# A change to a kernel

A Trainium2 kernel in raw Bass. Each change is traced through the code before it is run; then its result is given, and at the end why.

## The inputs

From the reference program:

~~~python
D_MODEL = 1024
BATCH = 1
SEQ = 512
DEPTH = 1
DEC_BATCH = 8
DEC_SEQ = 1
PAST_LEN = 4096
PAGE_SIZE = 128
PLE_DIM = 256
N_HEADS = 16
QK_NOPE = 64
QK_ROPE = 32
V_HEAD = 64
Q_LORA = 384
KV_LORA = 256
ROPE_THETA = 10000.0
ATTN_SCALE = (QK_NOPE + QK_ROPE) ** -0.5
Q_BLOCK = 128
C_CONV = 512
CONV_WIDTH = 31
CONV_STATE = CONV_WIDTH - 1
N_GROUPS = 4
EXPERTS_PER_GROUP = 8
N_EXPERTS = N_GROUPS * EXPERTS_PER_GROUP
TOP_K = 2
D_EXPERT = 256
MOE_BLOCK = 128
DN_ALPHA = (2 * DEPTH) ** 0.25
DN_BETA = (8 * DEPTH) ** -0.25
LN_EPS = 1e-5
RMS_EPS = 1e-6
NEG_INF = -1e30
OFF_KV = Q_LORA
OFF_KR = OFF_KV + KV_LORA
OFF_CONV = OFF_KR + QK_ROPE
OFF_GA = OFF_CONV + 2 * C_CONV
OFF_GB = OFF_GA + D_MODEL
D_IN = OFF_GB + D_MODEL
IN_OFFSETS = (OFF_KV, OFF_KR, OFF_CONV, OFF_GA, OFF_GB)
kernel_name = "hybrid_conv_mla_hiermoe_deepnorm_step"
~~~

The reference program's inputs, by name, type and shape:

~~~text
x_prompt: float32 [1, 512, 1024]
x_sample: float32 [8, 1, 1024]
cache_ckv: float32 [1, 320, 128, 256]
cache_krope: float32 [1, 320, 128, 32]
state_conv: float32 [1, 8, 30, 512]
page_table: int32 [8, 32]
p_prompt: float32 [1, 1, 512, 256]
p_sample: float32 [1, 8, 1, 256]
w_in: float32 [1, 1024, 3744]
q_norm_g: float32 [1, 384]
w_uq: float32 [1, 384, 1536]
kv_norm_g: float32 [1, 256]
w_uk: float32 [1, 256, 16, 64]
w_uv: float32 [1, 256, 16, 64]
w_o_attn: float32 [1, 1024, 1024]
w_dw: float32 [1, 31, 512]
b_dw: float32 [1, 512]
conv_ln_g: float32 [1, 512]
conv_ln_b: float32 [1, 512]
w_pw2: float32 [1, 512, 1024]
w_out: float32 [1, 1024, 1024]
ln1_g: float32 [1, 1024]
ln1_b: float32 [1, 1024]
w_group: float32 [1, 1024, 4]
w_router: float32 [1, 1024, 32]
w_gate: float32 [1, 32, 1024, 256]
w_up: float32 [1, 32, 1024, 256]
w_down: float32 [1, 32, 256, 1024]
ln2_g: float32 [1, 1024]
ln2_b: float32 [1, 1024]
w_ple_gate: float32 [1, 1024, 1024]
w_ple_proj: float32 [1, 256, 1024]
ple_norm_g: float32 [1, 1024]
~~~

## The kernel

This version passes the check below. Parts that the changes do not touch are left out, as marked.

~~~python
from contextlib import ExitStack
import numpy as np
import concourse.bass as bass
from concourse import mybir
F32 = mybir.dt.float32
I32 = mybir.dt.int32
U32 = mybir.dt.uint32
ALU = mybir.AluOpType
ACT = mybir.ActivationFunctionType
AX = mybir.AxisListType
P = 128
D = 1024
NPR = 512
NS = 8
T = NPR + NS
TH = T // 2
KD = D // P
QL, KVL, ROPE, NOPE, VH = 384, 256, 32, 64, 64
KQ, KKV = QL // P, KVL // P
HEADS = 16
PAIRS = HEADS // 2
CC = 512
KC = CC // P
CW = 31
NA = KKV + 1 + KQ + 2 * KC
B_CKV, B_KR, B_CQ, B_CA, B_CB = 0, KKV, KKV + 1, KKV + 1 + KQ, KKV + 1 + KQ + KC
PAIRW = KQ * P + 2 * KKV * P
# ... lines 28 to 34 stand in the diff
CAP = 64
EPAIRS = NEXP // 2
# ... lines 37 to 93 left out
assert len(K_STEP) == len(T_STEP) == STEPS and len(V_STEP) == STEPS - 1
TAPS_AT, TAPS_END = 2 * AT["a", B_CKV], 2 * AT["cs", 0] - 2
TAPS_LESS = {("ks", 0): 0.2, ("gb", 0): 0.7, ("gb", 1): 0.1, ("kv", 0): 0.0, **{("gb", j): 0.6 for j in range(2, 8)}}
TAPS_PART = [TAPS_LESS.get(UNITS[q // 2], 1.0) for q in range(TAPS_AT, TAPS_END)]
# ... lines 98 to 104 stand in the diff
R_EARLY = 39
R_EXP, R_EXP2, R_RANK, R_IDX, R_IDS, R_STEPS = 43, 48, 51, 74, 78, 92
# ... lines 107 to 109 left out
SCALE = float((NOPE + ROPE) ** -0.5)
ALPHA = float(2.0 ** 0.25)
PRODUCTS = ["m1", "m6", "m2", "m7", "m5", "m4", "m3"]
# ... lines 113 to 163 left out
VQG, VKG, VBD, VLG, VLB, VDW = 0, 3, 5, 9, 13, 17
# ... lines 165 to 172 left out
A_HT = 12480
# ... lines 174 to 176 left out
A_ACC = A_EXS + KC * NS * CW
# ... lines 178 to 180 left out
A_QS = A_SQ + 5 * T
A_QN = A_QS + 512
# ... lines 183 to 201 stand in the diff
A_KT = A_QT + 8 * NPR
A_V = A_KT + 4 * NPR
# ... lines 204 to 207 left out
assert A_PT + 2 * 2048 <= A_END1
# ... lines 209 to 270 left out
def decoder_layer(nc, a, o):
    ctx = ExitStack()
    with ctx:
        def sb(name, shape, dt=F32):
            return ctx.enter_context(nc.sbuf_tensor(name, shape, dt))
# ... lines 276 to 278 left out
        ps = ctx.enter_context(nc.psum_tensor("ps", [P, 8, 512], F32))
        def at(off, n):
            return arena[:, off:off + n]
# ... lines 282 to 285 left out
        ident, ones, utri, maskw = con[:, CI:CI + P], con[:, C1:C1 + P], con[:, CU:CU + P], con[:, CM:CM + 512]
        xT = at(A_XT, KD * T).rearrange("p (k t) -> p k t", k=KD)
        hT = at(A_HT, NA * T).rearrange("p (b t) -> p b t", b=NA)
# ... lines 289 to 306 left out
        ukt = at(A_UKT, 8 * KVL).rearrange("p (i n) -> p i n", i=8)
        qs = at(A_QS, 512)
# ... lines 309 to 323 stand in the diff
        decay = sb("decay", [P, STEPS])
        rsd = sb("rsd", [P, STEPS])
# ... lines 326 to 332 stand in the diff
        kT = at(A_KT, 4 * NPR).rearrange("p (s x t) -> p s x t", s=2, x=2)
        vv = at(A_V, 2 * NPR).rearrange("p (s j v) -> p s j v", s=2, j=4)
# ... lines 335 to 338 left out
        mx = sb("mx", [P, 2, 4])
# ... lines 340 to 389 left out
        two, upto, before, place, far, near, shift = (route(32) for _ in range(7))
# ... lines 391 to 439 left out
        s_ini = sem("s_ini")
# ... lines 441 to 457 left out
        s_qd = sem("s_qd")
        s_kv = [sem("s_kva"), sem("s_kvb")]
        s_kvp = [sem("s_kvpa"), sem("s_kvpb")]
        s_ks = sem("s_ks")
        s_st = sem("s_st")
# ... lines 463 to 466 left out
        s_td2 = sem("s_td2")
        s_vs = sem("s_vs")
        s_oa = sem("s_oa")
        s_cs = sem("s_cs")
        s_cse = sem("s_cse")
        s_new = sem("s_new")
        s_fin = sem("s_fin")
# ... lines 474 to 496 left out
        s_olt = sem("s_olt")
# ... lines 498 to 565 left out
                self.yd = sem(n + "yd")
        m = Moe("m_")
# ... lines 568 to 573 stand in the diff
                    ready(k)
                for j in range(4):
                    y = nc.tensor.matmul(ps[32 * j:32 * j + NS, bank, 0:D // 4], rows(k),
# ... lines 577 to 586 left out
        def _(sp):
# ... lines 588 to 599 left out
            numbers = [sp.alloc_register(f"sp_page{j}") for j in range(SPN)]
            def step_pages(n):
                sp.load(numbers, pages[0:1, STEPS * n:STEPS * n + SPN])
                for j in range(SPN):
# ... lines 604 to 609 stand in the diff
            step_pages(1)
            for n in range(2, STEPS):
                if n == 8:
# ... lines 613 to 616 left out
                    sp.dma_start(o["ckv"], hT[:, B_CKV:B_CKV + KKV, :]).then_inc(s_out, 16)
                    sp.dma_start(o["krope"], hT[64:96, B_KR, :]).then_inc(s_out, 16)
# ... lines 619 to 639 left out
            sp.wait_ge(s_fin, 1)
# ... lines 641 to 653 left out
            sp.dma_start(x1[0:NS, 4], a["x"][NPR:T]).then_inc(s_xl, 16)
# ... lines 655 to 785 left out
        def _(pe):
            mm = nc.tensor.matmul
            tr = nc.tensor.transpose
# ... lines 789 to 911 left out
            def query_latent():
                pe.wait_ge(s_qa, 3)
                pe.wait_ge(s_qd, 1)
# ... lines 915 to 921 left out
            def latent_turn():
                pe.wait_ge(s_qa, 4)
                for i in range(4):
                    for c in range(KKV):
                        y = tr(ps[:, 4 + i // 2, KVL * (i % 2) + c * P:KVL * (i % 2) + (c + 1) * P],
                               qlt[:, i * KVL + c * P:i * KVL + (c + 1) * P], ident)
                y.then_inc(s_q4, 1)
# ... lines 929 to 948 stand in the diff
                pe.wait_ge(s_ep, n + 1)
                if n == 0:
# ... lines 951 to 957 stand in the diff
                s = n % 2
                pe.wait_ge(s_td2, n + 1)
                if n == 0:
                    pe.wait_ge(s_qa, 3)
# ... lines 962 to 971 stand in the diff
                mm(ps[:, 7, 0:256], qn.rearrange("p i t -> p (i t)")[:, 0:P], qn.rearrange("p i t -> p (i t)"), start=True, stop=True)
# ... lines 973 to 1026 left out
            def scores(p, s, x):
# ... lines 1028 to 1030 left out
                    pe.wait_ge(s_kout, 2 * p + 2)
                pe.wait_ge(s_rout, 2 * hh + 2)
# ... lines 1033 to 1039 stand in the diff
                    for i in tiles:
                        c0 = P if i == 2 else 0
                        y = mm(ps[:, bank, c0:c0 + (i + 1) * P], qT[:, p % 4, x, i * P:(i + 1) * P],
                               kT[:, s, x, 0:(i + 1) * P], start=True, stop=True)
                    y.then_inc(s_s, 1)
            def turn(p, s, x):
                hh = 2 * p + x
                for bank, tiles in ((5, (0, 2)), (7, (1,)), (6, (3,))):
                    pe.wait_ge(s_pr, 4 * hh + {5: 2, 7: 3, 6: 4}[bank])
# ... lines 1049 to 1058 stand in the diff
                        pe.wait_ge(s_ta, 2 * hh)
                        if x == 0:
                            pe.wait_ge(s_ot, p)
                    for i in tiles:
                        c0 = P if i == 2 else 0
                        for j in range(i + 1):
                            y = tr(ps[:, bank, c0 + j * P:c0 + (j + 1) * P],
# ... lines 1066 to 1075 left out
            def own_turn():
                pe.wait_ge(s_nrm, N_NRM)
                unit_out(NU - 2)
                for c in range(KKV):
                    y = tr(ps[0:NS, 2, c * P:(c + 1) * P], hT[:, B_CKV + c, NPR:T], ident)
# ... lines 1081 to 1094 stand in the diff
                           start=True, stop=True)
                y.then_inc(s_cs, 1)
# ... lines 1097 to 1116 stand in the diff
                pe.wait_ge(s_ot, hi)
                if lo == 0:
# ... lines 1119 to 1131 left out
            gen_k(0, 0)
            own_scores(1)
# ... lines 1134 to 1139 stand in the diff
                scores(p, s, 0)
                if p == 0:
# ... lines 1142 to 1167 left out
            def second_block():
                pe.wait_ge(s_wo[1][0], 16)
                pe.wait_ge(s_mx, 4 * HEADS)
# ... lines 1171 to 1174 left out
            def block_pair(i):
                q0, n = 2 * ((i + 1) % 2), i // 2 + 1 + (i % 2)
                wa, wc = wo[q0], wo[q0 + 1]
                def product(name, left, right):
                    bank, at_n = product_bank(i, name), PRODUCTS.index(name)
                    if i == 0 and bank < 4:
                        pe.wait_ge(s_bt, SUM["b0" if bank < 2 else "b1"])
# ... lines 1182 to 1412 left out
            for u, t in enumerate(ORDER2):
# ... lines 1414 to 1418 left out
                if u == 1:
                    narrow(6, lambda k: fbT[:, 1, k, 0:NS], lambda k: plg[k]).then_inc(s_h, 1)
# ... lines 1421 to 1446 left out
        def _(act):
# ... lines 1448 to 1450 left out
            def soft_step(n):
                g = n % 8
                act.wait_ge(s_st, 2 * n + 2)
                if g > 0:
# ... lines 1455 to 1467 stand in the diff
            block_in(1)
            act.wait_ge(s_x[2], 16)
            for b in range(2, 4):
                block_in(b)
            for i in range(NU):
                kind, j = UNITS[i]
                pair = ps[:, banks_of(i):banks_of(i) + 2, 0:TH]
                if i in PAIRED:
# ... lines 1476 to 1479 left out
                    av(half_out(i, 0, 0), ps[:, paired_bank(p, 0), 0:TH], ACT.Copy).then_inc(s_m1, 1)
                if 2 * i == QSUMS:
                    act.wait_ge(s_ss, 1)
                    av(tmph[:, 2], ps[:, 4:6, 0:TH], ACT.Sqrt, bias=eps[:, 0:1], scale=1.0 / QL).then_inc(s_rt, 1)
                if 2 * i == QHEADS:
                    act.wait_ge(s_q1, 1)
                    av(qs, ps[:, 6, :], ACT.Copy).then_inc(s_qa, 1)
                if 2 * i == QLATENT:
                    act.wait_ge(s_q4, 1)
                    av(qlt, ps[:, 4:6, :].rearrange("p a n -> p (a n)"), ACT.Copy).then_inc(s_qa, 1)
# ... lines 1490 to 1504 left out
                elif kind == "a":
                    if j == B_CQ:
                        act.wait_ge(s_ini, N_INI)
                    av(hTh[:, j], pair, ACT.Sigmoid if j >= B_CB else ACT.Copy).then_inc(s_ua, 1)
                elif kind in ("kr", "kv"):
                    av(hTh[:, B_KR], pair, ACT.Copy).then_inc(s_ua, 1)
                elif kind == "ks":
                    av(tmph[:, 1], pair, ACT.Sqrt, bias=eps[:, 0:1], scale=1.0 / KVL).then_inc(s_ua, 1)
                elif kind == "gb":
                    if j == 0:
                        act.wait_ge(s_gl, 2 * KC)
                    av(sigBh[:, j], pair, ACT.Copy).then_inc(s_ua, 1)
                elif kind == "ga":
# ... lines 1518 to 1520 left out
                    av(mixh[:, j], pair, ACT.Copy).then_inc(s_ua, 1)
                elif kind == "cs" and j == 1:
                    av(tmph[:, 1], pair, ACT.Sqrt, bias=eps[:, 1:2], scale=1.0 / CC).then_inc(s_ua, 1)
# ... lines 1524 to 1526 left out
                if 2 * i + 1 == QTURN:
                    act.wait_ge(s_q2, 1)
                    q4 = ps[0:64, 7, :].rearrange("p (i j t) -> p j i t", i=4, j=4)
                    for half in range(2):
                        av(qn[64 * half:64 * half + 64, :, 0:NS].rearrange("p (j i) t -> p j i t", j=2),
                           q4[:, 2 * half:2 * half + 2, :, 24:32], ACT.Copy).then_inc(s_qa, 1)
                if kind == "kv":
                    act.wait_ge(s_ua, TAKEN_ACT[i])
                    av(tmp[64:128, 0], hT[0:64, B_KR], ACT.Copy).then_inc(s_rt, 1)
# ... lines 1536 to 1556 left out
                if (kind, j) == ("cs", 1):
                    for c in range(KC):
                        act.wait_ge(s_ln, 6 + c)
                        av(aT[:, c], aT[:, c], ACT.Silu, bias=vec[:, VLB + c:VLB + c + 1],
                           scale=vec[:, VLG + c:VLG + c + 1]).then_inc(s_sqc, 1)
            def out_n(p):
                act.wait_ge(s_gn, p + 1)
                for x in range(2):
                    av(qT[0:64, p % 4, x], ps[64 * x:64 * x + 64, 0, :], ACT.Copy).then_inc(s_nout, 1)
            def out_k(p, s):
                act.wait_ge(s_gk, p + 1)
                for x in range(2):
                    av(kT[0:64, s, x], ps[64 * x:64 * x + 64, 1, :], ACT.Copy).then_inc(s_kout, 1)
            def soft(p, x):
                hh = 2 * p + x
                for n, i in enumerate((0, 2, 1, 3)):
                    act.wait_ge(s_mx, 4 * hh + n + 1)
                    nc.scalar.mul(nb[:, x, i:i + 1], mx[:, x, i:i + 1], -SCALE).then_inc(s_nb, 1)
                    act.wait_ge(s_nb, 4 * hh + n + 1)
                    q = prob[:, x, POFF[i]:POFF[i] + (i + 1) * P]
                    av(q, q, ACT.Exp, bias=nb[:, x, i:i + 1], scale=SCALE, accum_out=rs[:, x, i:i + 1]).then_inc(s_ex, 1)
            def out_p(p, x):
# ... lines 1579 to 1581 left out
                for n, (bank, i) in enumerate(((7, 1), (6, 3))):
                    act.wait_ge(s_tp, 3 * hh + n + 2)
                    av(pT[:, x, 0:i + 1, i * P:(i + 1) * P], ps[:, bank, 0:(i + 1) * P].rearrange("p (j q) -> p j q", q=P),
                       ACT.Copy).then_inc(s_ta, 1)
            def out_o(p):
                act.wait_ge(s_o, p + 1)
# ... lines 1588 to 1594 stand in the diff
            for p in range(PAIRS):
                q = 1 - p % 2
# ... lines 1597 to 1601 left out
                if p == 0:
                    act.wait_ge(s_os, 1)
                    av(oT[:, :, NPR:T], ps[:, 5, 0:PAIRS * NS].rearrange("p (k b) -> p k b", k=PAIRS),
                       ACT.Copy).then_inc(s_ose, 1)
# ... lines 1606 to 1615 left out
            for i in range(3):
# ... lines 1617 to 1619 left out
                av(m1s, ps[:, product_bank(i, "m1"), 0:TH], ACT.Copy).then_inc(s_m1, 1)
            def x1_out(u):
# ... lines 1622 to 1625 left out
                for h in range(2):
                    av(x1T[:, 4 * h:4 * h + 4, 0:n], ps[:, 4 + h, :].rearrange("p (k n) -> p k n", k=4)[:, :, 0:n],
                       ACT.Copy).then_inc(s_fe, 1)
            def x1_out_last():
                act.wait_ge(s_fx, TILES)
                act.wait_ge(s_fl, 2 * (TILES - 1) - 1)
                for k in range(4):
                    av(x1T[:, k], ps[:, 4, k * P:(k + 1) * P], ACT.Identity, bias=vec[:, VL1B + k:VL1B + k + 1],
                       scale=vec[:, VL1G + k:VL1G + k + 1]).then_inc(s_fe, 1)
            def logits_out(u):
                n = ROWS[ORDER[u]]
                act.wait_ge(s_fl, 2 * u + 1)
                av(lT[:, 0:n], ps[:, 6 + u % 2, 0:n], ACT.Copy).then_inc(s_fe, 1)
            act.wait_ge(s_f, 1)
            for j in range(4):
                av(parts[0:NS, j * D // 4:(j + 1) * D // 4], ps[32 * j:32 * j + NS, 1, 0:D // 4], ACT.Copy).then_inc(s_fc, 1)
            for u, t in enumerate(ORDER):
                n = ROWS[t]
                act.wait_ge(s_fd, FD * u + 4)
                av(rstd[0:n, 0:1], mv[0:n, 1:2], ACT.Sqrt, bias=eps[0:n, 1:2]).then_inc(s_fa, 1)
# ... lines 1646 to 1704 left out
            def turned(u):
                n = ROWS[ORDER2[u]]
                if u == 0:
                    for k in range(KD):
                        act.wait_ge(s_ht, 1 + k // 4)
                        av(fbT[:, 0, k], ps[:, 4 + k // 4, (k % 4) * P:(k % 4 + 1) * P], ACT.Identity,
                           bias=vec[:, VL2B + k:VL2B + k + 1], scale=vec[:, VL2G + k:VL2G + k + 1]).then_inc(s_hc, 1)
# ... lines 1712 to 1728 left out
            def squares(u):
# ... lines 1730 to 1733 left out
                av(rms[0:n, 1:2], rms[0:n, 0:1], ACT.Sqrt, bias=eps[0:n, 0:1], scale=1.0 / D).then_inc(s_hs, 1)
# ... lines 1735 to 1763 left out
            av(rms[:, 1:2], rms[:, 0:1], ACT.Sqrt, bias=eps[:, 0:1], scale=1.0 / D).then_inc(s_hs, 1)
        @block.vector
        def _(dve):
            v = nc.vector
            v.memset(qn, 0.0).then_inc(s_ini, 1)
            v.memset(eps[:, 0:1], RMS_EPS).then_inc(s_ini, 1)
            v.memset(eps[:, 1:2], LN_EPS).then_inc(s_ini, 1)
            v.memset(eps[:, 2:3], LN_EPS / ALPHA ** 2).then_inc(s_ini, 1)
            v.memset(ext[:, :, 0:CW - 1], 0.0).then_inc(s_ini, 1)
# ... lines 1773 to 1778 stand in the diff
                for c in range(KC):
                    dve.wait_ge(s_ua, TAKEN_ACT[AT["a", B_CB + c]])
                    v.tensor_tensor(ext[:, c, CW - 1:CW - 1 + NPR], hT[:, B_CA + c, 0:NPR], hT[:, B_CB + c, 0:NPR],
                                    ALU.mult).then_inc(s_gl, 1)
                    v.tensor_tensor(exs[:, c, :, CW - 1], hT[:, B_CA + c, NPR:T], hT[:, B_CB + c, NPR:T],
                                    ALU.mult).then_inc(s_gl, 1)
            def conv_s(chunks_of):
                e3 = exw.rearrange("p (b w) -> p b w", b=NS)
                for c in chunks_of:
# ... lines 1788 to 1793 left out
                    v.tensor_reduce(aT[:, c, NPR:T], e3, AX.X, ALU.add).then_inc(s_sc, 1)
# ... lines 1795 to 1797 left out
            def taps(lo, hi):
                for m in range(lo, hi):
# ... lines 1800 to 1806 left out
                        y = v.scalar_tensor_tensor(out=aT[:, c, 0:NPR], in0=win, scalar=wt, in1=aT[:, c, 0:NPR],
                                                   op0=ALU.mult, op1=ALU.add)
# ... lines 1809 to 1815 stand in the diff
                else:
                    v.tensor_scalar(negm[:, n:n + 1], peak[:, n:n + 1], -SCALE, negm[:, n - 1:n], ALU.mult,
                                    ALU.min).then_inc(s_st, 1)
            def turned(n):
                dve.wait_ge(s_ep, n + 1)
                if n % 8 == 0:
                    v.tensor_copy(lsum[:, n:n + 1], rsd[:, n:n + 1]).then_inc(s_ls, 1)
                else:
                    dve.wait_ge(s_dc, n - n // 8)
                    dve.wait_ge(s_ls, n)
                    v.scalar_tensor_tensor(out=lsum[:, n:n + 1], in0=lsum[:, n - 1:n], scalar=decay[:, n:n + 1],
                                           in1=rsd[:, n:n + 1], op0=ALU.mult, op1=ALU.add).then_inc(s_ls, 1)
            def summed(n):
# ... lines 1829 to 1840 stand in the diff
                if q in T_STEP:
# ... lines 1842 to 1921 left out
            for i in range(NU):
# ... lines 1923 to 1931 left out
                if (kind, j) == ("a", B_CQ + 2):
# ... lines 1933 to 1936 left out
                    v.reciprocal(tmp[:, 2], tmp[:, 2]).then_inc(s_nrm, 1)
# ... lines 1938 to 1942 left out
                if 2 * i + 1 == QTURN:
                    dve.wait_ge(s_q2, 1)
                    v.tensor_scalar(qr[64:128].rearrange("p (i j b) -> p i j b", i=4, j=4),
                                    ps[64:128, 7, :].rearrange("p (i j t) -> p i j t", i=4, j=4)[:, :, :, 24:32],
                                    con[64:128, CRQ:CRQ + 1], None, ALU.mult).then_inc(s_qd, 1)
# ... lines 1948 to 1954 stand in the diff
                if 2 * i + 1 == QLTURN:
# ... lines 1956 to 1963 stand in the diff
                        dve.wait_ge(s_sig, 3 + j // 4)
                    dve.wait_ge(s_pu, PU[i])
                    v.tensor_tensor(mixh[:, j], pair, mixh[:, j], ALU.mult).then_inc(s_ud, 1)
                elif (kind, j) == ("cs", 0):
# ... lines 1968 to 1981 left out
                if (kind, j) == ("ks", 0):
                    dve.wait_ge(s_rt, 2)
                    kr, sw = hT[:, B_KR], tmp[:, 0]
                    v.tensor_tensor(sw[64:96], sw[64:96], rsg[64:96], ALU.mult).then_inc(s_nrm, 1)
                    v.tensor_tensor(sw[96:128], sw[96:128], rsin[96:128], ALU.mult).then_inc(s_nrm, 1)
                    v.tensor_tensor(kr[64:96], kr[64:96], rcos[64:96], ALU.mult).then_inc(s_nrm, 1)
                    v.tensor_tensor(kr[96:128], kr[96:128], rsg[96:128], ALU.mult).then_inc(s_nrm, 1)
                    dve.wait_ge(s_nrm, 8)
                    v.tensor_tensor(kr[64:128], kr[64:128], sw[64:128], ALU.add).then_inc(s_nrm, 1)
                if (kind, j) == ("gb", 1):
# ... lines 1992 to 1994 left out
                    v.reciprocal(tmp[:, 1], tmp[:, 1]).then_inc(s_nrm, 1)
# ... lines 1996 to 2013 left out
                if (kind, j) == ("cs", 1):
                    dve.wait_ge(s_ua, TAKEN_ACT[i])
                    v.reciprocal(tmp[:, 2], tmp[:, 1]).then_inc(s_ln, 1)
# ... lines 2017 to 2019 left out
            def out_r(g, heads):
                dve.wait_ge(s_gr, g + 1)
                for hd in heads:
                    rows, p = slice(32 * hd, 32 * hd + 32), 2 * g + hd // 2
                    for r0, table in ((64, rcos), (96, rsin)):
                        v.tensor_tensor(qT[r0:r0 + 32, p % 4, hd % 2], ps[rows, 1, :], table[rows, 0:NPR],
                                        ALU.mult).then_inc(s_rout, 1)
# ... lines 2027 to 2029 left out
            def masks(p, x):
# ... lines 2031 to 2033 left out
                for n, i in enumerate((0, 2, 1, 3)):
                    dve.wait_ge(s_s, 3 * hh + (1, 1, 2, 3)[n])
                    dve.sem_inc(s_own, 1)
                    bank, c0 = (2, 3, 2, 4)[i], P if i == 2 else 0
# ... lines 2038 to 2040 left out
            def scale(p, x):
                hh = 2 * p + x
                for n, i in enumerate((0, 2, 1, 3)):
                    dve.wait_ge(s_ex, 4 * hh + n + 1)
                    v.reciprocal(rr[:, x, i:i + 1], rs[:, x, i:i + 1]).then_inc(s_rc, 1)
# ... lines 2046 to 2048 left out
            def out_p(p, x):
# ... lines 2050 to 2052 left out
                dve.wait_ge(s_tp, 3 * hh + 1)
                for i in (0, 2):
# ... lines 2055 to 2103 stand in the diff
                if p + 1 < PAIRS and p % 2 == 1:
                    out_r(p // 2 + 1, range(4))
# ... lines 2106 to 2481 left out
            def last(u):
# ... lines 2483 to 2488 left out
                v.reciprocal(rms[0:n, 2:3], rms[0:n, 1:2]).then_inc(s_hb, 1)
# ... lines 2490 to 2513 left out
            for h in range(3):
# ... lines 2515 to 2519 left out
                if h == 2:
                    v.tensor_tensor_reduce(sqf[:, part], q, q, 1.0, 0.0, ALU.mult, ALU.add, rms[:, 5:6]).then_inc(s_hs, 1)
                    dve.wait_ge(s_hs, 2 * TILES + 1)
                    v.tensor_reduce(rms[:, 0:1], rms[:, 3:6], AX.X, ALU.add).then_inc(s_hb, 1)
# ... lines 2524 to 2526 left out
            v.reciprocal(rms[:, 2:3], rms[:, 1:2]).then_inc(s_hb, 1)
# ... lines 2528 to 2535 left out
        def _(pool):
            gp = nc.gpsimd
            numbers = [pool.alloc_register(f"pool_page{j}") for j in range(STEPS - SPN)]
            def step_pages(n):
                pool.load(numbers, pages[0:1, STEPS * n + SPN:STEPS * (n + 1)])
                for j in range(STEPS - SPN):
# ... lines 2542 to 2547 stand in the diff
            step_pages(1)
            for n in range(2, STEPS):
                pool.wait_ge(s_vs, n - 1)
                step_pages(n)
            pool.wait_ge(s_vs, STEPS - 1)
            pool.wait_ge(s_nrm, N_NRM)
            for s in range(2):
                for x in range(2):
                    gp.tensor_copy(kT[64:128, s, x], hT[64:128, B_KR, 0:NPR]).then_inc(s_kf, 1)
# ... lines 2557 to 2592 left out
            def extra(p, s, i):
                pool.wait_ge(m.xt, p + 1)
                gp.tensor_copy(idc[:, s:s + 1], idx[:, bass.ds(p + 2, 1)]).then_inc(m.ic, 1)
                gp.tensor_copy(idc[:, 2 + s:3 + s], idy[:, bass.ds(p, 1)]).then_inc(m.ic, 1)
                gp.tensor_copy(idc[:, 4:5], idx[:, bass.ds(p, 1)]).then_inc(m.ic, 1)
# ... lines 2598 to 2655 left out
def laid_out(i):
# ... lines 2657 to 2660 left out
    kr = w_in[:, o_kr:o_kr + ROPE]
# ... lines 2662 to 2682 left out
    state = np.zeros((P, KC, NS, CW), np.float32)
    state[..., :CW - 1] = i["state_conv"][0].transpose(2, 0, 1).reshape(KC, P, NS, CW - 1).transpose(1, 0, 2, 3)
    ex = np.concatenate([i["w_gate"][0], i["w_up"][0]], -1).reshape(NEXP, KD, P, 2 * DE).transpose(0, 2, 1, 3)
    dn = i["w_down"][0].reshape(NEXP, 2, P, D).transpose(0, 2, 1, 3)
    con, rope = constants()
    rows = np.stack([i[n][0] for n in ("ln1_g", "ln1_b", "ln2_g", "ln2_b", "ple_norm_g")])
# ... lines 2689 to 2695 stand in the diff
        "w_out": chunks(i["w_out"][0]),
# ... lines 2697 to 2703 stand in the diff
    }
    return {n: np.ascontiguousarray(v) for n, v in out.items()}
OUTS = {"y": (T, D), "ckv": (P, KKV, T), "krope": (ROPE, T), "conv_p": (P, KC, CW - 1), "conv_s": (P, KC, NS, CW)}
def kernel(**inputs):
# ... lines 2708 to 2716 left out
    y, ckv, kr, cp, cs = (r[f"out_{n}"] for n in ("y", "ckv", "krope", "conv_p", "conv_s"))
    ckv = ckv.transpose(2, 1, 0).reshape(T, KVL)
    kr = kr.T
# ... lines 2720 to 2724 left out
~~~

## The check

Each version is built for the chip and then run in the instruction-level simulator with its race detector on. The run must end, and the outputs must be finite and agree with the reference within bounds. A version can fail by a data race, a semaphore race, a deadlock, NaN or inf, wrong values, a read of memory that it has not written, or a refusal by the build. The simulator fills memory that was never written with NaN and refuses most reads of bytes that still belong to an earlier tile.

## Change 1, to the kernel above

~~~diff
--- before.py
+++ after.py
@@ -28,7 +28,8 @@
 ROPEW = KQ * P
 PAGE, NPAGES = 128, 32
 NPOOL = 5 * NS * NPAGES // 4
-REC = 2 * P + P // 4 + KVL
+REC = 2 * P + KVL
+SIDES, HH = 2, 16
 STEPS = 16
 SPN = 10
 NEXP, NGRP, EPG, DE = 32, 4, 8, 256
@@ -98,7 +99,7 @@
 X_AT = [0, 1, 3, 5, KD]
 WARM = 3
 LAST_AT = [0, 512, 896, D]
-N_INI = 8
+N_INI = 9
 N_NRM = 4 + 5 + 3
 CONV_STEPS = KC * CW
 LN_STEPS, FD = 10, 7
@@ -183,19 +184,22 @@
 A_QR = A_QN + 256
 A_W1R = A_OT
 A_QLAT = A_R5
-A_QRZ = A_QLAT + KKV * NS * 32
-A_O = A_QRZ + 4 * NS * 32
+A_QRZ = A_QLAT + SIDES * KKV * NS * 32
+A_O = A_QRZ + 2 * NS * 32
 A_OLAT = A_O + 2 * KVL
 A_OLT = A_OLAT + 2 * KVL
 A_RQ = A_OLT + 512
 A_RC = A_RQ + T
 A_RS = A_RC + T
 A_P = A_RS + T
+A_SWAP = A_P + 512
 A_PTS = A_P + 1024
+A_O2 = A_PTS + 512
 A_KV = A_PTS + 1024
 A_WUQ = A_KV + STEPS * REC
 A_UKT = A_WUQ + KQ * 2048
-A_END1 = A_KV + 2 * STEPS * REC
+A_KR = A_KV + 2 * STEPS * REC
+A_END1 = A_KR + 2 * 4 * P
 assert A_QR + P <= A_OT and A_W1R + 4 * 1024 <= A_XT and A_UKT + 2048 <= A_END1
 A_PAIR = A_XT
 A_QT = A_KV
@@ -309,15 +313,16 @@
         qn = at(A_QN, 256).rearrange("p (i t) -> p i t", i=8)
         qr = at(A_QR, P)
         qlt = at(A_P, 1024)
-        qlat = at(A_QLAT, KKV * NS * 32).rearrange("p (c b h) -> p c b h", c=KKV, b=NS)
-        qrz = at(A_QRZ, 4 * NS * 32).rearrange("p (j b h) -> p j b h", j=4, b=NS)
+        qlat = at(A_QLAT, SIDES * KKV * NS * 32).rearrange("p (c x b h) -> p c x b h", c=KKV, x=SIDES, b=NS)
+        qrz = at(A_QRZ, 2 * NS * 32).rearrange("p (j b h) -> p j b h", j=2, b=NS)
         rec = at(A_KV, 2 * STEPS * REC).rearrange("p (s j n) -> p s j n", s=2, j=STEPS)
         kvr = at(A_KV, 2 * STEPS * REC).rearrange("p (s b u n) -> p s b u n", s=2, b=4, u=4)
-        prb = at(A_P, 1024).rearrange("p (s n) -> p s n", s=2)
-        pts = at(A_PTS, 1024).rearrange("p (s n) -> p s n", s=2)
-        osum = at(A_O, 2 * KVL).rearrange("p (r n) -> p r n", r=2)
-        olat = at(A_OLAT, 2 * KVL).rearrange("p (r n) -> p r n", r=2)
-        olT = at(A_OLT, 512).rearrange("p (r c n) -> p r c n", r=2, c=KKV)
+        krr = at(A_KR, 2 * 4 * P).rearrange("p (s b n) -> p s b n", s=2, b=4)
+        prb = at(A_P, 512).rearrange("p (s n) -> p s n", s=2)
+        pts = at(A_PTS, 512).rearrange("p (s n) -> p s n", s=2)
+        swap = at(A_SWAP, P)
+        osum = [at(off, SIDES * KVL) for off in (A_O, A_O2)]
+        olT = at(A_OLT, 256).rearrange("p (r c n) -> p r c n", r=2, c=KKV)
         wuv = at(A_W1R + 2048, 2048).rearrange("p (c n) -> p c n", c=KKV)
         peak = sb("peak", [P, STEPS])
         negm = sb("negm", [P, STEPS])
@@ -326,7 +331,7 @@
         lsum = sb("lsum", [P, STEPS])
         fin = sb("fin", [P, 20])
         ckvs = at(A_TMP, KVL)[0:NS]
-        krs = sb("krs", [32, NS])
+        krs = sb("krs", [P, NS])
         pw = at(A_PAIR, 2 * PAIRW).rearrange("p (s n) -> p s n", s=2)
         wr = at(A_ROPEW, 2 * ROPEW).rearrange("p (s n) -> p s n", s=2)
         qT = at(A_QT, 8 * NPR).rearrange("p (s x t) -> p s x t", s=4, x=2)
@@ -568,6 +573,9 @@
         def weight_slot(p):
             return p % 3, p // 3 + 1
         OV_SLOT, OV_LOADS = 0, sum(k % 3 == 0 for k in range(EPAIRS))
+        def page_keys(n, j):
+            b, u = divmod(j, 4)
+            return krr[64 * (u // 2):64 * (u // 2) + 64, n % 2, b, 64 * (u % 2):64 * (u % 2) + 64]
         def narrow(bank, rows, w, ready=None):
             for k in range(KD):
                 if ready is not None:
@@ -604,6 +612,9 @@
                     pg = sp.snap(numbers[j], min_val=0, max_val=NPOOL - 1)
                     sp.dma_start(rec[:, n % 2, j], a["kv"][bass.ds(pg, 1)].rearrange("a p n -> (a p) n")
                                  ).then_inc(s_kv[n % 2], 16)
+                for j in range(SPN):
+                    pg = sp.snap(numbers[j], min_val=0, max_val=NPOOL - 1)
+                    sp.dma_start(page_keys(n, j), a["kr"][bass.ds(pg, 1)].rearrange("a p n -> (a p) n")).then_inc(s_kv[n % 2], 16)
             sp.wait_ge(s_con, 112)
             step_pages(0)
             sp.wait_ge(s_q4, 1)
@@ -929,20 +940,21 @@
             def k_step(n):
                 s, r = n % 2, n // 8
                 if n == 0:
-                    pe.wait_ge(s_qd, 7)
+                    pe.wait_ge(s_qd, 9)
                 elif n >= 2:
                     pe.wait_ge(s_ep, n - 1)
-                pe.wait_ge(s_kv[s], 16 * SPN * (n // 2 + 1))
-                pe.wait_ge(s_kvp[s], 16 * (STEPS - SPN) * (n // 2 + 1))
+                pe.wait_ge(s_kv[s], 32 * SPN * (n // 2 + 1))
+                pe.wait_ge(s_kvp[s], 32 * (STEPS - SPN) * (n // 2 + 1))
                 bank = 4 + s
                 for c in range(KKV):
+                    for x in range(SIDES):
+                        for bb in range(4):
+                            mm(ps[32 * bb:32 * bb + 32, bank, 0:2 * P], qlat[:, c, x, 4 * r + bb, :],
+                               kvr[:, s, bb, 2 * x:2 * x + 2, c * P:(c + 1) * P], start=(c == 0 and x == 0), stop=False)
+                for j in range(2):
                     for bb in range(4):
-                        mm(ps[32 * bb:32 * bb + 32, bank, :], qlat[:, c, 4 * r + bb, :], kvr[:, s, bb, :, c * P:(c + 1) * P],
-                           start=(c == 0), stop=False)
-                for j in range(4):
-                    for bb in range(4):
-                        y = mm(ps[32 * bb:32 * bb + 32, bank, :].rearrange("p (u j i) -> p j u i", u=4, j=4)[:, j],
-                               qrz[:, j, 4 * r + bb, :], kvr[:, s, bb, :, 2 * P:2 * P + 32], start=False, stop=(j == 3))
+                        y = mm(ps[32 * bb:32 * bb + 32, bank, 0:2 * P].rearrange("p (u j i) -> p j u i", u=2, j=2)[:, j],
+                               qrz[:, j, 4 * r + bb, :], krr[:, s, bb].rearrange("p (u i) -> p u i", u=2), start=False, stop=(j == 1))
                 y.then_inc(s_ks, 1)
             def k_turn(n):
                 s = n % 2
@@ -951,7 +963,7 @@
                     pe.wait_ge(s_qd, 5)
                 else:
                     pe.wait_ge(s_td2, n)
-                for u in range(4):
+                for u in range(2):
                     y = tr(ps[:, 6, u * P:(u + 1) * P], prb[:, s, u * P:(u + 1) * P], ident)
                 y.then_inc(s_tn, 1)
             def v_step(n):
@@ -962,10 +974,11 @@
                     pe.wait_ge(s_qd, 1)
                 else:
                     pe.wait_ge(s_oa, n)
-                for u in range(4):
-                    for bb in range(4):
-                        y = mm(ps[32 * bb:32 * bb + 32, 7, 0:KVL], pts[:, s, u * P + 32 * bb:u * P + 32 * bb + 32],
-                               kvr[:, s, bb, u, 2 * P + 32:REC], start=(u == 0), stop=(u == 3))
+                for x in range(SIDES):
+                    for u in range(2):
+                        for bb in range(4):
+                            y = mm(ps[32 * bb:32 * bb + 32, 7, x * KVL:(x + 1) * KVL], pts[:, s, u * P + 32 * bb:u * P + 32 * bb + 32],
+                                   kvr[:, s, bb, 2 * x + u, 2 * P:REC], start=(u == 0), stop=(u == 1))
                 y.then_inc(s_vs, 1)
             pe.wait_ge(s_ini, 1)
             for _ in range(WARM):
@@ -1033,7 +1046,7 @@
                 if hh == 0:
                     pe.wait_ge(s_kf, 4)
                     pe.wait_ge(s_cse, 1)
-                    pe.wait_ge(s_new, 3)
+                    pe.wait_ge(s_new, 7)
                 else:
                     pe.wait_ge(s_mx, 4 * hh)
                 for bank, tiles in ((2, (0, 2)), (3, (1,)), (4, (3,))):
@@ -1049,10 +1062,8 @@
                     if hh == 0:
                         if bank == 5:
                             pe.wait_ge(s_ose, 1)
-                        elif bank == 7:
-                            pe.wait_ge(s_oa, STEPS)
                         else:
-                            pe.wait_ge(s_olt, 1)
+                            pe.wait_ge(s_olt, 2)
                     elif bank == 5:
                         pe.wait_ge(s_td, 2 * hh)
                     elif bank == 7:
@@ -1081,14 +1092,21 @@
                 y.then_inc(s_cs, 1)
             def own_scores(r):
                 if r == 0:
-                    pe.wait_ge(s_cse, 2)
+                    pe.wait_ge(s_cse, 3)
                     pe.wait_ge(s_ep, STEPS)
+                    pe.wait_ge(s_qd, 11)
+                    pe.wait_ge(s_st, 2 * STEPS)
+                    mm(ps[:, 4, 2:4], swap, negm[:].rearrange("p (r g) -> p r g", r=2)[:, :, 7], start=True, stop=True)
                 for bb in range(4):
                     b = 4 * r + bb
                     for c in range(KKV):
-                        mm(ps[32 * bb:32 * bb + 32, 4, r:r + 1], qlat[:, c, b, :], hT[:, B_CKV + c, NPR + b:NPR + b + 1],
-                           start=(c == 0), stop=False)
-                    mm(ps[32 * bb:32 * bb + 32, 4, r:r + 1], qrz[0:32, 0, b, :], krs[:, b:b + 1], start=False, stop=True)
+                        for x in range(SIDES):
+                            mm(ps[32 * bb:32 * bb + 32, 4, r:r + 1], qlat[:, c, x, b, :],
+                               hT[:, B_CKV + c, NPR + b:NPR + b + 1], start=(c == 0 and x == 0), stop=False)
+                    mm(ps[32 * bb:32 * bb + 32, 4, r:r + 1], qrz[:, 0, b, :], krs[:, b:b + 1], start=False, stop=True)
+            def own_sums():
+                pe.wait_ge(s_new, 5)
+                mm(ps[:, 4, 4:6], swap, fin[:, 10:12], start=True, stop=True).then_inc(s_cs, 1)
             def own_rows():
                 for r in range(2):
                     y = mm(ps[:, 5, r * KVL:(r + 1) * KVL], con[0:NS, CSV + r * P:CSV + (r + 1) * P], ckvs[:, :],
@@ -1097,20 +1115,22 @@
             def out_turn():
                 pe.wait_ge(s_fin, 1)
                 pe.wait_ge(s_td2, STEPS)
-                for r in range(2):
-                    for c in range(KKV):
-                        y = tr(ps[:, 6, (2 * r + c) * P:(2 * r + c + 1) * P], olat[:, r, c * P:(c + 1) * P], ident)
+                for x in range(SIDES):
+                    for r in range(2):
+                        for c in range(KKV):
+                            y = tr(ps[:, 6 + x, (2 * r + c) * P:(2 * r + c + 1) * P],
+                                   osum[r][:, (KKV * x + c) * P:(KKV * x + c + 1) * P], ident)
                 y.then_inc(s_cs, 1)
             def out_heads():
                 pe.wait_ge(s_w1[2], 16 * 9)
                 pe.wait_ge(s_w1[3], 16 * 9)
-                pe.wait_ge(s_olt, 1)
+                pe.wait_ge(s_olt, 2)
                 for hd in range(HEADS):
                     x = hd % 2
                     for c in range(KKV):
                         y = mm(ps[64 * x:64 * x + 64, 5, (hd // 2) * NS:(hd // 2 + 1) * NS],
                                wuv[:, c, hd * VH:(hd + 1) * VH],
-                               olT[:, :, c].rearrange("p r (b h) -> p r b h", h=32)[:, :, :, hd],
+                               olT[:, :, c].rearrange("p r (b h) -> p r b h", h=HH)[:, :, :, hd],
                                start=(c == 0), stop=(c == KKV - 1))
                 y.then_inc(s_os, 1)
             def first_block(lo, hi):
@@ -1134,6 +1154,7 @@
             v_step(STEPS - 1)
             own_rows()
             gen_r(0)
+            own_sums()
             gen_v(0, 0)
             for p in range(PAIRS):
                 s, q = p % 2, 1 - p % 2
@@ -1455,13 +1476,13 @@
                     av(decay[:, n:n + 1], negm[:, n - 1:n], ACT.Exp, bias=negm[:, n:n + 1], scale=-1.0).then_inc(s_dc, 1)
                 if n >= 2:
                     act.wait_ge(s_tn, n - 1)
-                av(prb[:, n % 2], ps[:, 4 + n % 2, :], ACT.Exp, bias=negm[:, n:n + 1], scale=SCALE,
+                av(prb[:, n % 2], ps[:, 4 + n % 2, 0:2 * P], ACT.Exp, bias=negm[:, n:n + 1], scale=SCALE,
                    accum_out=rsd[:, n:n + 1]).then_inc(s_ep, 1)
             def turned(n):
                 act.wait_ge(s_tn, n + 1)
                 if n >= 2:
                     act.wait_ge(s_vs, n - 1)
-                av(pts[:, n % 2], ps[:, 6, :], ACT.Copy).then_inc(s_td2, 1)
+                av(pts[:, n % 2], ps[:, 6, 0:2 * P], ACT.Copy).then_inc(s_td2, 1)
             act.dma_start(w1[:, 0, 0:2], a["w1"][0, :, 0:2]).then_inc(s_w1[0], 16)
             act.dma_start(w1[:, 0, 2:KD], a["w1"][0, :, 2:KD]).then_inc(s_half, 16)
             act.wait_ge(s_x[0], 16)
@@ -1588,7 +1609,7 @@
                 av(oT[:, p, 0:NPR], ps[:, 7, :], ACT.Copy).then_inc(s_ot, 1)
             out_n(0)
             out_k(0, 0)
-            act.wait_ge(s_new, 3)
+            act.wait_ge(s_new, 4)
             av(fin[:, 4:8], fin[:, 0:4], ACT.Exp).then_inc(s_fe2, 1)
             for k in range(2):
                 act.dma_start(ybd[k * T:k * T + P], a["zeros"]).then_inc(s_zf, 16)
@@ -1773,6 +1794,7 @@
             v.memset(qlat, 0.0).then_inc(s_ini, 1)
             v.memset(qrz, 0.0).then_inc(s_ini, 1)
             v.memset(fin[:], 0.0).then_inc(s_ini, 1)
+            v.memset(krs[:], 0.0).then_inc(s_ini, 1)
             dve.wait_ge(s_ini, N_INI)
             def glu():
                 dve.wait_ge(s_bt, SUM[f"c12p.{PAIRS_OF - 1}"])
@@ -1809,7 +1831,7 @@
                     y.then_inc(s_cv, 1)
             def peaks(n):
                 dve.wait_ge(s_ks, n + 1)
-                v.tensor_reduce(peak[:, n:n + 1], ps[:, 4 + n % 2, :], AX.X, ALU.max).then_inc(s_st, 1)
+                v.tensor_reduce(peak[:, n:n + 1], ps[:, 4 + n % 2, 0:2 * P], AX.X, ALU.max).then_inc(s_st, 1)
                 dve.wait_ge(s_st, 2 * n + 1)
                 if n % 8 == 0:
                     v.tensor_scalar(negm[:, n:n + 1], peak[:, n:n + 1], -SCALE, None, ALU.mult).then_inc(s_st, 1)
@@ -1829,12 +1851,12 @@
                 r = n // 8
                 dve.wait_ge(s_vs, n + 1)
                 if n % 8 == 0:
-                    v.tensor_copy(osum[:, r], ps[:, 7, 0:KVL]).then_inc(s_oa, 1)
+                    v.tensor_copy(osum[r], ps[:, 7, :]).then_inc(s_oa, 1)
                 else:
                     dve.wait_ge(s_dc, n - n // 8)
                     dve.wait_ge(s_oa, n)
-                    v.scalar_tensor_tensor(out=osum[:, r], in0=osum[:, r], scalar=decay[:, n:n + 1],
-                                           in1=ps[:, 7, 0:KVL], op0=ALU.mult, op1=ALU.add).then_inc(s_oa, 1)
+                    v.scalar_tensor_tensor(out=osum[r], in0=osum[r], scalar=decay[:, n:n + 1],
+                                           in1=ps[:, 7, :], op0=ALU.mult, op1=ALU.add).then_inc(s_oa, 1)
             def steps(q):
                 if q in V_STEP:
                     summed(V_STEP[q])
@@ -1948,7 +1970,7 @@
                 if 2 * i == QLATENT:
                     dve.wait_ge(s_q4, 1)
                     for q in range(4):
-                        v.tensor_copy(qrz[32 * q:32 * q + 32, q, :, 0:HEADS].rearrange("p b (j i) -> p b j i", j=4),
+                        v.tensor_copy(qrz[32 * q:32 * q + 32, q % 2, :, HH * (q // 2):HH * (q // 2 + 1)].rearrange("p b (j i) -> p b j i", j=4),
                                       ps[32 * q:32 * q + 32, 6, 0:P].rearrange("p (i j b) -> p b j i", i=4, j=4)
                                       ).then_inc(s_qd, 1)
                 paired_out(2 * i + 1)
@@ -1956,8 +1978,12 @@
                     dve.wait_ge(s_q4, 2)
                     lat = ps[:, 4:6, :].rearrange("p a n -> p (a n)").rearrange("p (i c j t) -> p c t j i", i=4, c=KKV, j=4)
                     for c in range(KKV):
-                        v.tensor_copy(qlat[:, c, :, 0:HEADS].rearrange("p b (j i) -> p b j i", j=4), lat[:, c, 0:NS]
-                                      ).then_inc(s_qd, 1)
+                        for x in range(SIDES):
+                            v.tensor_copy(qlat[:, c, x, :, HH * x:HH * (x + 1)].rearrange("p b (j i) -> p b j i", j=4), lat[:, c, 0:NS]
+                                          ).then_inc(s_qd, 1)
+                    halves = [y.rearrange("p (b x h) -> p b x h", x=SIDES, h=HH) for y in (swap, ident)]
+                    for x in range(SIDES):
+                        v.tensor_copy(halves[0][:, :, x], halves[1][:, :, 1 - x]).then_inc(s_qd, 1)
                 if kind == "pw":
                     steps(2 * i)
                     if j in (0, 4):
@@ -2055,49 +2081,61 @@
                     c0 = P if i == 2 else 0
                     v.tensor_copy(pT[:, x, 0:i + 1, i * P:(i + 1) * P],
                                   ps[:, 5, c0:c0 + (i + 1) * P].rearrange("p (j q) -> p j q", q=P)).then_inc(s_td, 1)
-            def own():
-                last = negm[:].rearrange("p (r g) -> p r g", r=2)[:, :, 7]
-                lpast = lsum[:].rearrange("p (r g) -> p r g", r=2)[:, :, 7]
+            last = negm[:].rearrange("p (r g) -> p r g", r=2)[:, :, 7]
+            lpast = lsum[:].rearrange("p (r g) -> p r g", r=2)[:, :, 7]
+            def own_weights():
                 dve.wait_ge(s_cs, 2)
                 v.scalar_tensor_tensor(out=fin[:, 8:10], in0=ps[:, 4, 0:2], scalar=-SCALE, in1=last, op0=ALU.mult,
                                        op1=ALU.min).then_inc(s_new, 1)
                 dve.wait_ge(s_new, 1)
+                v.tensor_tensor(fin[:, 8:10], ps[:, 4, 2:4], fin[:, 8:10], ALU.min).then_inc(s_new, 1)
+                dve.wait_ge(s_new, 2)
                 v.tensor_tensor(fin[:, 0:2], fin[:, 8:10], last, ALU.subtract).then_inc(s_new, 1)
                 v.scalar_tensor_tensor(out=fin[:, 2:4], in0=ps[:, 4, 0:2], scalar=SCALE, in1=fin[:, 8:10], op0=ALU.mult,
                                        op1=ALU.add).then_inc(s_new, 1)
                 dve.wait_ge(s_fe2, 1)
                 dve.wait_ge(s_ls, STEPS)
                 v.tensor_tensor(fin[:, 10:12], lpast, fin[:, 4:6], ALU.mult).then_inc(s_new, 1)
-                dve.wait_ge(s_new, 4)
-                v.tensor_tensor(fin[:, 10:12], fin[:, 10:12], fin[:, 6:8], ALU.add).then_inc(s_new, 1)
                 dve.wait_ge(s_new, 5)
-                v.reciprocal(fin[:, 12:14], fin[:, 10:12]).then_inc(s_new, 1)
+                v.tensor_tensor(fin[:, 12:14], fin[:, 10:12], fin[:, 6:8], ALU.add).then_inc(s_new, 1)
+            def own():
                 dve.wait_ge(s_new, 6)
+                dve.wait_ge(s_cs, 3)
+                v.tensor_tensor(fin[:, 12:14], ps[:, 4, 4:6], fin[:, 12:14], ALU.add).then_inc(s_new, 1)
+                dve.wait_ge(s_new, 7)
+                v.reciprocal(fin[:, 12:14], fin[:, 12:14]).then_inc(s_new, 1)
+                dve.wait_ge(s_new, 8)
                 v.tensor_tensor(fin[:, 14:16], fin[:, 4:6], fin[:, 12:14], ALU.mult).then_inc(s_new, 1)
                 v.tensor_tensor(fin[:, 16:18], fin[:, 6:8], fin[:, 12:14], ALU.mult).then_inc(s_new, 1)
-                dve.wait_ge(s_new, 8)
+                dve.wait_ge(s_new, 10)
                 dve.wait_ge(s_oa, STEPS)
                 for r in range(2):
-                    v.tensor_scalar(osum[:, r], osum[:, r], fin[:, 14 + r:15 + r], None, ALU.mult).then_inc(s_new, 1)
-                dve.wait_ge(s_new, 10)
-                v.scalar_tensor_tensor(out=olat[:, 0], in0=ps[:, 5, 0:KVL], scalar=fin[:, 16:17], in1=osum[:, 0],
-                                       op0=ALU.mult, op1=ALU.add)
-                v.scalar_tensor_tensor(out=olat[:, 1], in0=ps[:, 5, KVL:2 * KVL], scalar=fin[:, 17:18], in1=osum[:, 1],
-                                       op0=ALU.mult, op1=ALU.add).then_inc(s_fin, 1)
+                    v.tensor_scalar(osum[r], osum[r], fin[:, 14 + r:15 + r], None, ALU.mult).then_inc(s_new, 1)
+                dve.wait_ge(s_new, 12)
+                for r in range(2):
+                    y = v.scalar_tensor_tensor(out=osum[r][:, 0:KVL], in0=ps[:, 5, r * KVL:(r + 1) * KVL], scalar=fin[:, 16 + r:17 + r],
+                                               in1=osum[r][:, 0:KVL], op0=ALU.mult, op1=ALU.add)
+                y.then_inc(s_fin, 1)
             dve.wait_ge(s_cs, 1)
             v.tensor_copy(ckvs[:], ps[0:NS, 2, 0:KVL]).then_inc(s_cse, 1)
-            v.tensor_copy(krs[:], hT[64:96, B_KR, NPR:T]).then_inc(s_cse, 1)
+            for x in range(SIDES):
+                v.tensor_copy(krs[64 * x:64 * x + 32, :], hT[64:96, B_KR, NPR:T]).then_inc(s_cse, 1)
             summed(STEPS - 1)
+            own_weights()
+            out_r(0, (0,))
             own()
-            out_r(0, (0, 1))
             out_v(0, 0)
             for p in range(PAIRS):
                 q = 1 - p % 2
                 masks(p, 0)
                 if p == 0:
-                    dve.wait_ge(s_cs, 3)
-                    v.tensor_copy(olT.rearrange("p r c n -> p (r c n)"), ps[:, 6, :]).then_inc(s_olt, 1)
-                    out_r(0, (2, 3))
+                    dve.wait_ge(s_cs, 4)
+                    sides = [ps[:, 6 + x, :].rearrange("p (n x h) -> p n x h", x=SIDES, h=HH)[:, :, x] for x in range(SIDES)]
+                    both = at(A_OLT, 256).rearrange("p (n h) -> p n h", h=HH)
+                    v.tensor_copy(both, sides[0]).then_inc(s_olt, 1)
+                    dve.wait_ge(s_olt, 1)
+                    v.tensor_tensor(both, sides[1], both, ALU.add).then_inc(s_olt, 1)
+                    out_r(0, (1, 2, 3))
                 else:
                     out_p(p - 1, 1)
                 scale(p, 0)
@@ -2542,6 +2580,10 @@
                     pg = pool.snap(numbers[j], min_val=0, max_val=NPOOL - 1)
                     pool.dma_start(rec[:, n % 2, SPN + j], a["kv"][bass.ds(pg, 1)].rearrange("a p n -> (a p) n")
                                    ).then_inc(s_kvp[n % 2], 16)
+                for j in range(STEPS - SPN):
+                    pg = pool.snap(numbers[j], min_val=0, max_val=NPOOL - 1)
+                    pool.dma_start(page_keys(n, SPN + j), a["kr"][bass.ds(pg, 1)].rearrange("a p n -> (a p) n")
+                                   ).then_inc(s_kvp[n % 2], 16)
             pool.wait_ge(s_con, 112)
             step_pages(0)
             pool.wait_ge(s_q4, 1)
@@ -2689,7 +2731,7 @@
     ple = np.concatenate([i["p_prompt"][0].reshape(NPR, -1), i["p_sample"][0].reshape(NS, -1)])
     ckv, ckr = i["cache_ckv"][0], i["cache_krope"][0]
     ckT = ckv.transpose(0, 2, 1).reshape(NPOOL, KKV, P, PAGE).transpose(0, 2, 1, 3).reshape(NPOOL, P, KKV * PAGE)
-    krT = ckr.reshape(NPOOL, 4, 32, ROPE).transpose(0, 1, 3, 2).reshape(NPOOL, P, 32)
+    krT = ckr.reshape(NPOOL, 2, 64, ROPE).transpose(0, 1, 3, 2).reshape(NPOOL, 2 * ROPE, 64)
     steps = i["page_table"].reshape(2, 4, NPAGES // 4, 4).transpose(0, 2, 1, 3)
     out = {
         "xT": chunks(x.T), "x": x, "w1": w1, "wuq": wuq, "ukt": ukt, "wpair": wpair, "wrope": wrope, "wo": blocks(i["w_o_attn"][0]),
@@ -2697,7 +2739,7 @@
         "w_rt": chunks(np.concatenate([i["w_group"][0], i["w_router"][0], np.zeros((D, 28), np.float32)], 1)),
         "wexp": np.concatenate([ex.reshape(NEXP, P, -1), dn.reshape(NEXP, P, -1)], -1),
         "w_plg": chunks(i["w_ple_gate"][0]), "w_plp": chunks(i["w_ple_proj"][0]), "plT": chunks(ple.T),
-        "kv": np.concatenate([ckT, krT, ckv], 2),
+        "kv": np.concatenate([ckT, ckv], 2), "kr": krT,
         "state": state, "vec": vec, "con": con, "rope": rope,
         "lnrows": np.broadcast_to(rows[None], (P, 5, D)), "pages": steps.reshape(1, -1),
         "zeros": np.zeros((P, D), np.float32),
~~~

### Trace

1. Hunks in order.
- `REC` goes 544 to 512; `SIDES, HH = 2, 16`; `N_INI` 9.
- Arena: `qlat` 1024, `qrz` 512, new `A_SWAP`, `A_O2`, `A_KR`; `A_END1` moves.
- Views: `krr`, `swap`, `osum` as two 512-wide regions, `prb`/`pts` 512, `olT` 256, `krs` 128 partitions.
- `page_keys` plus extra "kr" DMAs on SP and Pool (`s_kv`, `s_kvp`).
- PE: `k_step`, `k_turn`, `v_step` reshaped (banks 4 to 7); waits in `scores` and `turn` changed; `own_scores` gains a swap matmul; new `own_sums`; `out_turn` uses banks 6 and 7.
- ACT: narrower reads, `s_new` 4.
- DVE: `krs` memset, new `qrz`/`qlat`/`swap` copies, `own` split in two, `out_r` calls regrouped from `(0, 1)`,`(2, 3)` to `(0,)`,`(1, 2, 3)`.
- Host: "kr" becomes its own input.

2. Space. Before: qlat 512 + qrz 1024, then 2·16·544 = 17408 words after `A_KV`. After: 1024 + 512, then 16384 + 1024 = 17408. `A_END1` is unchanged. `A_UKT + 2048` = `A_KV` + 8192 + 6144 + 2048 = `A_KR`, inside the assert, and `krr` overlaps neither wuq nor ukt.

3. Page DMAs. Each step now gives 2·10·16 = 320 on `s_kv[s]` and 2·6·16 = 192 on `s_kvp[s]`. `k_step` waits `32 * SPN * (n // 2 + 1)`: 320 for n=0,1, 640 for n=2, 2560 for n=15. These are full counts. The Pool issues step n after `s_vs >= n - 1`, which follows k_step(n-2), so `krr` slot reuse is ordered; the SP's per-step wait is left out. `page_keys` for u=0..3 covers partitions 0:64/64:128 × columns 0:64/64:128, so every `krr[:, s, b]` is filled.

4. `s_qd`. qr gives 1, the qrz copies 2 to 5, the qlat copies 6 to 9, the swap copies 10 and 11. `k_step(0)` waits 9 and `own_scores(0)` waits 11; both match. Does `swap` clash with `qlt = at(A_P, 1024)`? The swap copies follow `dve.wait_ge(s_q4, 2)`, raised by the last transpose of `latent_turn` that reads `qlt`. `prb` now ends at `A_P + 512`, so `swap` survives.

5. k_step arithmetic. Side x of `qlat` is non-zero only in rows 16x..16x+15 and meets pages 2x, 2x+1. For rope, `qrz` quadrant q fills j = q%2, rows 16·(q//2). `krr` partitions 64x + 32·kh + r hold key half kh of pages 2x+u. So j=0 uses quadrants 0 and 2, keys 0..63; j=1 quadrants 1 and 3, keys 64..127; output column u·128 + j·64 + i agrees with the latent layout. `start` is set once per quadrant.

6. v_step. In bank 7, x=0 runs u=0,1 for all bb and finishes before x=1 sets `start`. The Trainium skill, "PSUM — Partial Sum Buffer", states that the first-matmul flag clears bits, not data, so columns 0:256 keep their sums. `osum[1]` at `A_O2` = `A_PTS + 512` lies past `pts` and ends at `A_KV`.

7. own_scores. The swap matmul writes columns 2:4 with start and stop; later groups clear bits only. `krs` rows 32:64 and 96:128 are zero from the memset, cancelling the quadrant 1 and 3 rows of `qrz[:, 0]`, which are themselves zero for j=0. `s_cse` counts 1 + 2 = 3. `s_ini` counts 9 memsets. The `s_cs` increment after own_scores/own_rows is partly left out.

8. `s_new`. `own_weights` gives 1, 2, 3, 4, then 5, 6; ACT waits 4 and covers `fin[:, 0:4]`. `own_sums` waits 5; DVE's bank 4 reads (1, 2, 4) are behind `s_fe2`, hence complete. `own` gives 7 (last bank 4 read), 8, 9, 10, 11, 12; `scores` waits 7. `s_cs`: own_turn 1, own rows 2, own_sums 3, out_turn 4. These agree.

9. `turn` drops `s_oa >= STEPS` for bank 7. `s_olt >= 2` follows `s_fin`, which follows `dve.wait_ge(s_oa, STEPS)`, so that is covered, and banks 6 and 7 have been read.

10. `out_r` regrouping. `out_r` gives two `s_rout` increments per head; `scores` waits `s_rout >= 2 * hh + 2`. Before: `out_r(0, (0, 1))` gave 4 ahead of the loop, enough for hh=0 (2) and hh=1 (4). After: only 2 exist ahead of the loop. Head 1's pair comes in `out_r(0, (1, 2, 3))`, after `masks(0, 0)`, `dve.wait_ge(s_cs, 4)` and the `olT` copies. Is there a cycle? `s_cs` 4 comes from `out_turn`. If the PE places `out_turn` before `scores(0, s, 1)`, none forms. The printed PE lines show `scores(p, s, 0)` then `if p == 0:`; the body is left out. In the passing code the DVE waited on out_turn's count before `scale(0, 0)` and later `masks(0, 1)`, and `scores` for hh=1 waits `s_mx >= 4` only, so the passing code does not fix the order; the printed `if p == 0:` directly after `scores(p, s, 0)` is the only evidence, and it fits `out_turn` there.

11. Bank 1 against the deferred read. `out_r` reads `ps[rows, 1, :]`. Head 1's rows 32:64 are now read later than before, together with heads 2 and 3. Bank 1 is also the bank of gen_k (`out_k` reads `ps[.., 1, :]`). Heads 2 and 3 were already read at that point, so the next PE write of bank 1 had to wait for `s_rout` 8; the total after the second call is 2 + 6 = 8, unchanged. The gen_k wait itself is left out.

12. `qT` writes. `qT` at `A_KV` aliases `kvr` slot 0 (4096 words; slot 0 spans 8192). `kT` and `vv` end at 7168, also in slot 0, last read by v_step(14). The old slot size was larger, but the overlap stays in slot 0. `out_r(0, (0,))` now precedes `own`, behind `s_gr` and `summed(15)`, which waits `s_vs >= 16`.

13. PE order at the tail: `gen_r(0)`, `own_sums()` waits `s_new` 5, which needs `s_fe2`; ACT reaches it after `out_n(0)`, `out_k(0, 0)`, both fed by earlier PE work. DVE `out_r` needs `s_gr` 1, already issued. `own` needs `s_cs` 3, and `gen_v` follows. No cycle shows. Does `own` read bank 4 while `gen_v` writes? Its bank is left out.

14. DVE neighbours. The in-place `osum[r][:, 0:KVL]` updates follow `s_new >= 12`; the first lacks an increment, but the two touch different regions and `s_fin` rides the second on a FIFO queue. The `both` add waits `s_olt >= 1` and takes one PSUM input. The own row is added on side-0 columns for all rows; `sides[1]` picks only side-1 rows from bank 7, so it counts once. The denominator is own side + own score + swapped side, equal on both sides since `krs` serves both.

15. Weighing. No printed line gives a certain fault. The riskiest new access is `swap` over `qlt`, closed by `dve.wait_ge(s_q4, 2)`, then bank 7 reuse, closed by `s_fin` and `s_olt >= 2`. Open risks lie in left-out waits (steps 10, 11, 13), a race first and a deadlock second. The forecast is a pass.

Verdict before the run: it passes the check (chance of passing: 66 in 100).

### Result

The version passed the check. It also gave the right result on a Trainium2 chip.

## Why change 1 passed

A near version failed with a data race:

~~~text
PsumBankConflict: PSUM bank conflict (core 0): PE WRITE(ps) and the earlier PE WRITE(ps) both use PSUM bank 4, partitions 0-31, and nothing orders them: the earlier instruction is PE instruction #1259 and engine PE is only synchronized with PE instructions through #1250. PSUM collision: two Tensor Engine matmuls from different row tiles (stationary operands at SBUF partitions 0 and 64, tiling mode 32x32) write the same PSUM bank quadrant (partitions 0-31 and 0-31) without ordering. The PE array runs different row tiles of one tiling mode concurrently; on trn2 this is NRT error 1004 (PSUM_COLLISION) at 4 or more fp32 columns per matmul and silently wrong sums at 1-2 columns.
[cut]
~~~

From that version to this one:

~~~diff
--- before.py
+++ after.py
@@ -100,5 +100,5 @@
 WARM = 3
 LAST_AT = [0, 512, 896, D]
-N_INI = 8
+N_INI = 9
 N_NRM = 4 + 5 + 3
 CONV_STEPS = KC * CW
@@ -332,5 +332,5 @@
         fin = sb("fin", [P, 20])
         ckvs = at(A_TMP, KVL)[0:NS]
-        krs = sb("krs", [32, NS])
+        krs = sb("krs", [P, NS])
         pw = at(A_PAIR, 2 * PAIRW).rearrange("p (s n) -> p s n", s=2)
         wr = at(A_ROPEW, 2 * ROPEW).rearrange("p (s n) -> p s n", s=2)
@@ -1093,5 +1093,5 @@
             def own_scores(r):
                 if r == 0:
-                    pe.wait_ge(s_cse, 2)
+                    pe.wait_ge(s_cse, 3)
                     pe.wait_ge(s_ep, STEPS)
                     pe.wait_ge(s_qd, 11)
@@ -1104,7 +1104,5 @@
                             mm(ps[32 * bb:32 * bb + 32, 4, r:r + 1], qlat[:, c, x, b, :],
                                hT[:, B_CKV + c, NPR + b:NPR + b + 1], start=(c == 0 and x == 0), stop=False)
-                    mm(ps[32 * bb:32 * bb + 32, 4, r:r + 1], qrz[0:32, 0, b, :], krs[:, b:b + 1], start=False, stop=False)
-                    mm(ps[32 * bb:32 * bb + 32, 4, r:r + 1], qrz[64:96, 0, b, :], hT[64:96, B_KR, NPR + b:NPR + b + 1],
-                       start=False, stop=True)
+                    mm(ps[32 * bb:32 * bb + 32, 4, r:r + 1], qrz[:, 0, b, :], krs[:, b:b + 1], start=False, stop=True)
             def own_sums():
                 pe.wait_ge(s_new, 5)
@@ -1797,4 +1795,5 @@
             v.memset(qrz, 0.0).then_inc(s_ini, 1)
             v.memset(fin[:], 0.0).then_inc(s_ini, 1)
+            v.memset(krs[:], 0.0).then_inc(s_ini, 1)
             dve.wait_ge(s_ini, N_INI)
             def glu():
@@ -2120,5 +2119,6 @@
             dve.wait_ge(s_cs, 1)
             v.tensor_copy(ckvs[:], ps[0:NS, 2, 0:KVL]).then_inc(s_cse, 1)
-            v.tensor_copy(krs[:], hT[64:96, B_KR, NPR:T]).then_inc(s_cse, 1)
+            for x in range(SIDES):
+                v.tensor_copy(krs[64 * x:64 * x + 32, :], hT[64:96, B_KR, NPR:T]).then_inc(s_cse, 1)
             summed(STEPS - 1)
             own_weights()
~~~

The riskiest place is the own-token rope term in `own_scores`. With two sides, side 0's rope query sits in `qrz[0:32, 0]` and side 1's in `qrz[64:96, 0]`.

The near version issued two back-to-back 32-row matmuls into `ps[32 * bb:32 * bb + 32, 4, r:r + 1]`, with stationary operands at partitions 0 and 64. The message names that pair: bank 4, partitions 0-31, tiling mode 32x32, nothing ordering them.

The rule stands in the message and in the Trainium skill, "PSUM — Partial Sum Buffer": different row tiles of one tiling mode run concurrently and must not write one bank quadrant unsynchronized. With one output column, the message gives silently wrong sums on trn2 (not run). The original kernel was safe because it had only the `qrz[0:32, ...]` matmul.

The passing version uses one 128-row matmul, `qrz[:, 0, b, :]` against `krs[:, b:b + 1]`, so there is no second row tile. This needs `krs = sb("krs", [P, NS])` with the key copied to rows 0:32 and 64:96. `v.memset(krs[:], 0.0)` makes rows 32:64 and 96:128 written zeros, and `N_INI = 9` counts it. `pe.wait_ge(s_cse, 3)` covers the `ckvs` copy and both `krs` copies.

The trace in hindsight. The pass was reached without the deciding reason. Step 7 checked the `krs` zeros, `s_cse` = 1 + 2 = 3 and 9 memsets, but never asked whether the rope matmul into bank 4 came from one row tile. Step 15 ranked `swap` over `qlt` as riskiest instead. Three remarks are false, and none bears on the verdict. Step 1 says `A_END1` moves, but its value is unchanged, as step 2 counts (17408 words after `A_KV` both times). Step 7 calls the `s_cs` increment partly left out, but it is printed: `own_scores` has none, and `own_rows` ends in `y.then_inc(s_cs, 1)`. Step 10 says `scores` for hh=1 waits on `s_mx >= 4` only, but it also waits on `s_rout >= 4`. Steps 3, 10, 11 and 13 rested on left-out lines, and step 10 inferred where `out_turn` is placed. The result settles the doubts of steps 10, 11 and 13: no deadlock over `s_rout` and `s_cs`, and no race reported on bank 1 or from `gen_v`.

To carry over. When a change splits a contraction across partition ranges and the matmuls write the same PSUM bank and quadrant, check the start partition and height of each stationary operand and the tiling mode: two 32-row tiles of one tiling mode at different starts need ordering between them. A single full-height matmul avoids the pair, provided the unused rows of its operands are written with finite values, and with zeros in at least one of the two operands.
